# A change to a kernel

A Trainium2 kernel in raw Bass. Each change is traced through the code before it is run; then its result is given, and at the end why.

## The inputs

From the reference program:

~~~python
D_MODEL = 1024
BATCH = 1
SEQ = 512
DEPTH = 2
N_EVEN = (DEPTH + 1) // 2
N_ODD = DEPTH // 2
EPS = 1e-6
D_FF = 2816
N_MEM = 256
XA_HEADS = 4
XA_HEAD_DIM = D_MODEL // XA_HEADS
A_HEADS = 8
A_HEAD_DIM = 64
A_WIDTH = A_HEADS * A_HEAD_DIM
KV_RANK = 256
IDX_HEADS = 8
IDX_DIM = 64
TOPK_MAX = 256
Q_BLOCK = 128
B_WIDTH = D_MODEL - A_WIDTH
B_BLOCKS = 8
B_BLOCK_DIM = B_WIDTH // B_BLOCKS
CONV_W = 4
LRU_C = 8.0
EVEN_SPLITS = (A_WIDTH, KV_RANK, IDX_HEADS * IDX_DIM, IDX_DIM, IDX_HEADS, B_WIDTH, B_WIDTH)
EVEN_IN = sum(EVEN_SPLITS)
GLA_HEADS = 4
GLA_DK = D_MODEL // 2
GLA_DV = D_MODEL
GLA_DKH = GLA_DK // GLA_HEADS
GLA_DVH = GLA_DV // GLA_HEADS
GLA_GATE_RANK = 16
GLA_TAU = 16.0
GLA_CHUNK = 64
ODD_SPLITS = (GLA_DK, GLA_DK, GLA_DV, GLA_GATE_RANK, GLA_DV)
ODD_IN = sum(ODD_SPLITS)
N_FFN1_PRE, N_FFN1_POST, N_MIX_PRE, N_MIX_POST, N_XA_PRE, N_XA_POST, N_MEM_NORM, N_FFN2_PRE, N_FFN2_POST = range(9)
N_NORMS = 9
~~~

The reference program's inputs, by name, type and shape:

~~~text
x: float32 [1, 512, 1024]
mem: float32 [1, 256, 1024]
norms: float32 [2, 9, 1024]
ffn_w_gu: float32 [2, 2, 1024, 5632]
ffn_w_down: float32 [2, 2, 2816, 1024]
xa_w_q: float32 [2, 1024, 1024]
xa_w_kv: float32 [2, 1024, 2048]
xa_w_o: float32 [2, 1024, 1024]
ev_w_in: float32 [1, 1024, 2376]
ev_kv_norm: float32 [1, 256]
ev_w_uk: float32 [1, 256, 512]
ev_w_uv: float32 [1, 256, 512]
ev_conv_w: float32 [1, 4, 512]
ev_conv_b: float32 [1, 512]
ev_w_ra: float32 [1, 8, 64, 64]
ev_b_ra: float32 [1, 8, 64]
ev_w_ri: float32 [1, 8, 64, 64]
ev_b_ri: float32 [1, 8, 64]
ev_lam: float32 [1, 512]
ev_w_out: float32 [1, 1024, 1024]
od_w_in: float32 [1, 1024, 3088]
od_w_g2: float32 [1, 16, 512]
od_b_g: float32 [1, 512]
od_head_norm: float32 [1, 256]
od_w_out: float32 [1, 1024, 1024]
~~~

## The kernel

This version passes the check below. Parts that the changes do not touch are left out, as marked.

~~~python
import math
import numpy as np
import concourse.bass as bass
from concourse import mybir
from contextlib import ExitStack
DM, SEQ, NMEM = 1024, 512, 256
DFF = 2816
P = 128
KT = DM // P
TT = SEQ // P
FT = DFF // P
MT = NMEM // P
EPS = 1e-6
UB = 8
UW = UB * P
# ... lines 16 to 25 left out
SLOTS = 4
LATE = 3
AHEAD = 4
PLAIN = 2
SEVEN = FT - PLAIN
# ... lines 31 to 43 left out
UNITS = {
    "ffn": [("gate_up", 2 * FT), ("down", len(DOWN))],
# ... lines 46 to 64 left out
def trunk(nc, parts, x, mem, wstream, cols, gains, post_gains, mem_gains, head_gain, w_ra, w_ri, w_g2, out):
    f32, f32r = mybir.dt.float32, mybir.dt.float32r
    ALU, ACT, AX = mybir.AluOpType, mybir.ActivationFunctionType, mybir.AxisListType
    U, NU = unit_starts(parts)
    NP = len(parts)
    ctx = ExitStack()
    with ctx:
        def sb(name, shape, dt=f32):
            return ctx.enter_context(nc.sbuf_tensor(name, shape, dt))
        def sem(name):
            return ctx.enter_context(nc.semaphore(name))
# ... lines 76 to 89 left out
        with ExitStack() as early:
            early.enter_context(nc.sbuf_tensor("x_upper", [P, KT, SEQ], f32r))
            w_late_x = early.enter_context(nc.sbuf_tensor("w_late_x", [P, 2, UW], f32r))
        x_both = sb("x_both", [P, 2, KT, SEQ], f32r)
        x_hi, x_lo = x_both[:, 0, :, :], x_both[:, 1, :, :]
        w_raw = sb("w_raw", [P, 2, UW])
        w_hi = sb("w_hi", [P, SLOTS, UW], f32r)
        w_lo = sb("w_lo", [P, SLOTS, UW], f32r)
# ... lines 98 to 106 left out
        with ExitStack() as own:
# ... lines 108 to 112 left out
            w_raw_odd = part_sb("w_raw_odd", [P, 2, UW])
        with ExitStack() as own:
            w_late = [own.enter_context(nc.sbuf_tensor(f"w_late{n}", [P, 2, UW], f32r)) for n in range(LATE)]
        with ExitStack() as own:
# ... lines 117 to 122 left out
            w_late_c = [part_sb("w_late_c0", [P, 2, UW], f32r)]
# ... lines 124 to 136 left out
            w_late_c += [part_sb(f"w_late_c{n}", [P, 2, UW], f32r) for n in range(1, LATE)]
# ... lines 138 to 191 left out
        w_in = [sem(f"w_in{n}") for n in range(4)]
        w_hi_ready = sem("w_hi_ready")
        w_ready = sem("w_ready")
        w_free = sem("w_free")
        cols_in = sem("cols_in")
        x_in = [sem(f"x_in{t}") for t in range(TT)]
        gain_in = sem("gain_in")
        row_in = sem("row_in")
        row_spread = sem("row_spread")
        consts = sem("consts")
        half_ssq = sem("half_ssq")
        full_ssq = sem("full_ssq")
        post_root = sem("post_root")
        pre_root = sem("pre_root")
        h_ready = sem("h_ready")
        h_sq = sem("h_sq")
        xs_ready = sem("xs_ready")
        xT_ready = sem("xT_ready")
        x_hi_ready = sem("x_hi_ready")
        x_ready = sem("x_ready")
        stat_link = sem("stat_link")
        gu_free = sem("gu_free")
        silu_ready = sem("silu_ready")
        act_hi_ready = sem("act_hi_ready")
        xf_ready = sem("xf_ready")
        t_sum = sem("t_sum")
# ... lines 218 to 223 stand in the diff
        kept = sem("kept")
        g_sum = sem("g_sum")
        g_fold = sem("g_fold")
        u_add = sem("u_add")
        u_first = sem("u_first")
        u_sum = sem("u_sum")
        act_ready = sem("act_ready")
        o_full = sem("o_full")
        block_in = [sem(f"block_in{n}") for n in range(3)]
        w_sum = sem("w_sum")
        a_sum = sem("a_sum")
        a_hi = sem("a_hi")
        a_ready = sem("a_ready")
        d_kept = sem("d_kept")
        d_sum = sem("d_sum")
        o_sq = sem("o_sq")
        f_ready = sem("f_ready")
        post_in = sem("post_in")
        p_free = sem("p_free")
        v_ready = sem("v_ready")
        mem_in = sem("mem_in")
        mem_sq = sem("mem_sq")
        mem_root = sem("mem_root")
        mem_n = sem("mem_n")
        memT_ready = sem("memT_ready")
        memT_hi = sem("memT_hi")
# ... lines 250 to 269 left out
        g_names = ["z_full", "z", "abs", "exp", "ln", "G", "e", "qk", "krT", "krt", "att_full", "att", "u_full",
                   "S", "o_full", "osq", "root", "on", "oT", "y", "y_hi", "y_ready", "w2_zero", "w2_in", "w2_hi", "w2_ready", "lr_hi", "gain_in",
# ... lines 272 to 284 left out
        for i, (kind, _, _) in enumerate(parts):
            for seg, k in UNITS[kind]:
                for q in range(k):
                    u = U[i, seg] + q
                    KIND.append(kind)
                    if seg == "gate_up" and q >= 2 * PLAIN:
# ... lines 291 to 309 left out
        for i, (kind, _, _) in enumerate(parts):
            for seg, k in UNITS[kind]:
                for q in range(k):
# ... lines 313 to 317 left out
                    if seg == "gate_up" and q >= 2 * PLAIN:
# ... lines 319 to 333 left out
        def weights(u, at=slice(None)):
            s = SLOT[u]
            if s >= SLOTS:
                place = w_late_x if s == SLOTS + LATE else (w_late_c if KIND[u] == "cross" else w_late)[s - SLOTS]
                return place[:, 0, at], place[:, 1, at]
# ... lines 339 to 378 left out
        def split_hi(act, v):
            act.wait_ge(w_in[RAW[v]], RAW_COUNT[v] * 16)
            if LAST_USE[v] is not None:
                act.wait_ge(w_free, LAST_USE[v] + 3)
            nc.scalar.activation(weights(v)[0], raw(v), ACT.Copy).then_inc(w_hi_ready, 1)
        def split_lo(dve, v):
            dve.wait_ge(w_hi_ready, v + 1)
            wh, wl = weights(v)
            nc.vector.tensor_tensor(wl, raw(v), wh.bitcast(f32), ALU.subtract).then_inc(w_ready, 1)
# ... lines 388 to 397 left out
        def half_slots(i, first, n):
            s, c = (SLOT[U[i, "gate_up"]] + first // 2) % SLOTS, first % 2 * SEQ
            return w_hi[:, s, c:c + n * SEQ], w_lo[:, s, c:c + n * SEQ]
        def pair_raw(par):
            return (w_raw if par == 0 else w_raw_odd)[:, :, :].rearrange("p a b -> p (a b)")
        def sums(par):
            return f[:, 2 * par:2 * par + 2, :].rearrange("p a b -> p (a b)")
        def pair_count(it, par, per, base):
            return it * (2 * per) + (per * par + base)
# ... lines 407 to 410 left out
        def by_tile(place, n):
            return place[:, n, :, :].rearrange("p k (t c) -> p t k c", c=P)
# ... lines 413 to 415 left out
        def pair_in(i, it, par, n):
            u = U[i, "gate_up"] + 2 * PLAIN + 2 * par + n
            return it * 16 + (RAW_COUNT[u] - PLAIN // 2) * 16
# ... lines 419 to 425 left out
        SEVENS = [nffn[i] * SEVEN - PLAIN for i in range(NP)]
# ... lines 427 to 430 left out
        def unit_tile(pe, v, like, dst, xh, xl):
            pe.wait_ge(w_ready, v + 1)
# ... lines 433 to 450 left out
        def stream_units():
            place, at = [], 0
            for i, (kind, _, _) in enumerate(parts):
                if kind == "ffn":
                    place += list(range(at, at + 2 * FT))
                    at += 2 * FT
                    for what, n, k in DOWN:
                        if what == "row":
                            place.append(at + n * (FT // 2) + k)
                        else:
                            place.append(at + block_unit(n, k) if n < 3 else None)
                    at += FT
                else:
                    n = sum(k for _, k in UNITS[kind])
                    place += list(range(at, at + n))
                    at += n
            for i, (kind, _, _) in enumerate(parts):
                if kind == "even":
                    sizes, at = dict(UNITS[kind]), place[U[i, UNITS[kind][0][0]]]
                    for seg in EVEN_STREAM:
                        for q in range(sizes[seg]):
                            place[U[i, seg] + q] = at
                            at += 1
            return place
# ... lines 475 to 512 left out
        def _(sp):
# ... lines 514 to 521 left out
            for i, (kind, _, _) in enumerate(parts):
                for seg, k in UNITS[kind]:
                    for u in range(max(2, U[i, seg]), U[i, seg] + k):
                        if seg == "down":
                            at = DOWN[u - U[i, seg]]
                            if at == ("block", 1, 0):
                                sp.wait_ge(w_free, U[i, "gate_up"] + 2 * PLAIN + 2)
# ... lines 529 to 531 left out
                            elif at == ("row", 1, BT):
                                sp.wait_ge(w_free, U[i, seg] - 2 + 3)
                                for k in range(BU):
                                    if k == 1:
                                        sp.wait_ge(prod, 5 * (SEVENS[i] + FT))
                                    sp.dma_start(AT22[k], block_rows(i, FT // 2 + BU + k)).then_inc(block_in[1], 16)
                            elif at == ("row", 0, BT):
                                sp.wait_ge(w_ready, U[i, seg] + DOWN.index(("block", 7, BU - 1)) + 1)
                                for k in range(BU):
                                    sp.dma_start(AT12[k], block_rows(i, BU + k)).then_inc(block_in[2], 16)
                        if RAW[u] is None:
                            continue
                        if RAW[u] >= 2 and u < U[i, seg] + 2 * PLAIN + 4:
                            sp.wait_ge(w_free, U[i, seg] + 3)
                        else:
                            sp.wait_ge(w_ready, RAW_BEFORE[u] + 1)
# ... lines 548 to 557 left out
        def _(pool):
# ... lines 559 to 565 left out
            def even(i):
# ... lines 567 to 603 left out
                def lower(v):
                    pool.wait_ge(w_hi_ready, v + 1)
                    pool.wait_ge(w_ready, v)
                    wh, wl = weights(v)
                    nc.gpsimd.tensor_tensor(wl, raw(v), wh.bitcast(f32), ALU.subtract).then_inc(w_ready, 1)
# ... lines 609 to 612 left out
                for c in range(LRUT):
                    T, R, Z = f_r[:, c, :], tmp[:, c, :], e_t[:, c % 2, :]
                    pool.wait_ge(e["sig"], LRUT + c + 1)
                    nc.gpsimd.tensor_tensor(e_xc[:, c, :], e_xc[:, c, :], f_i[:, c, :], ALU.mult).then_inc(e["t2"], 1)
                    pool.wait_ge(e["tanh"], c + 1)
                    link(nc.gpsimd.tensor_scalar(R, R, 0.5, 0.5, ALU.mult, ALU.add))
                    link(nc.gpsimd.tensor_tensor(Z, T, R, ALU.mult))
                    link(nc.gpsimd.tensor_tensor(Z, Z, R, ALU.add))
                    link(nc.gpsimd.tensor_scalar(Z, Z, -1.0, 2.0, ALU.mult, ALU.add))
                    link(nc.gpsimd.tensor_tensor(R, R, Z, ALU.mult))
                    pool.wait_ge(e["t2"], c + 1)
                    nc.gpsimd.tensor_scalar(f_i[:, c, :], R, 2.0, -1.0, ALU.mult, ALU.add).then_inc(e["bv"], 1)
                    if c < 2:
                        lower(U[i, "q"] + 1 + c + AHEAD)
                def poly(c):
                    G, Z = e_gate[:, c, :], e_t[:, c % 2, :]
                    pool.wait_ge(p_free, PT0[i, "gate"] + c + 3)
                    if c >= 2:
                        pool.wait_ge(e["gelu"], c - 1)
                    link(nc.gpsimd.tensor_tensor(Z, G, G, ALU.mult))
                    link(nc.gpsimd.tensor_scalar(Z, Z, 0.044715, 1.0, ALU.mult, ALU.add))
                    nc.gpsimd.tensor_tensor(Z, Z, G, ALU.mult).then_inc(e["poly"], 1)
                poly(0)
                poly(1)
                for c in range(LRUT):
                    pool.wait_ge(e["sqrt"], c + 1)
                    link(nc.gpsimd.tensor_tensor(tmp[:, c, :], e_root[c], tmp[:, c, :], ALU.mult))
                    nc.gpsimd.tensor_tensor(e_xc[:, c, :], tmp[:, c, :], e_xc[:, c, :], ALU.mult)\
                        .then_inc(e["prod"], 1)
                poly(2)
                poly(3)
            def ffn(i):
                s0 = SEVENS[i]
                def up_second(it, par):
                    pool.wait_ge(kept, pair_count(it, par, 4, 4 * s0 + 4))
                    nc.gpsimd.tensor_tensor(K5, K5, K3, ALU.add).then_inc(u_add, 1)
                    pool.wait_ge(u_add, pair_count(it, par, 1, s0 + 1))
                    k5 = tmp[:, 0:1, :]
                    nc.gpsimd.tensor_tensor(act_tile(it, par)[:, 1:2, :], k5[:, :, 0:HB], k5[:, :, HB:SEQ], ALU.add)\
                        .then_inc(u_sum, 1)
# ... lines 653 to 662 stand in the diff
                pool.wait_ge(gs["keep"], 1)
                nc.gpsimd.memset(g_keep[:, :].rearrange("p (c t) -> p c t", t=P)[:, :, 0:1], 0.0)\
                    .then_inc(gs["keep"], 1)
                nc.gpsimd.memset(g_mask[:, :], 1.0).then_inc(gs["mask"], 1)
                pool.wait_ge(gs["mask"], 1)
                nc.gpsimd.affine_select(out=g_mask[:, :], in_=g_mask[:, :], compare_op=ALU.is_ge, fill=0.0, base=0,
                                        pattern=[[1, P]], channel_multiplier=-1).then_inc(gs["mask"], 1)
                nc.gpsimd.memset(g_att[:, :, :], 0.0).then_inc(gs["zero"], 1)
            for i in range(NP):
                if i > 0 and parts[i][0] in ("even", "gla"):
                    pool.wait_ge(h_ready, TT * i)
                if parts[i][0] == "ffn":
                    ffn(i)
                elif parts[i][0] == "even":
                    even(i)
                elif parts[i][0] == "gla":
                    gla(i)
        @block.scalar
        def _(act):
            nc.scalar.dma_start(gain_row, gains[0:1, :]).then_inc(row_in, 16)
            nc.scalar.dma_start(col[:, :], cols).then_inc(cols_in, 16)
            act.sem_inc(p_free, 2)
            def post_square(i, hf, t):
                u0, nu = OUT[i]
                if t < TT - 1:
                    act.wait_ge(o_full, (TT - 1) * (2 * i + hf) + t + 1)
# ... lines 689 to 794 left out
                    whole(1, (1,))
                    upper(2)
                    whole(2)
                    upper(3)
                    whole(3)
                if i == 0:
                    act.wait_ge(cols_in, 16)
                if i + 1 < NP:
                    act.wait_ge(xs_ready, TT * (i + 1))
                    if parts[i][0] not in ("even", "ffn"):
                        next_gain(i)
                return upper
            def ffn(i):
                n0, u0, s0, d0 = nffn[i] * FT, U[i, "gate_up"], SEVENS[i], U[i, "down"]
                act.preload_act_table(ACT.Silu)
                def silu(j):
                    act.wait_ge(w_free, u0 + 2 * j + 4)
                    if j >= 2:
                        act.wait_ge(gu_free, n0 + j + 1)
                    nc.scalar.activation(tmp[:, j % 2, :], bank(2 * (j % 2)), ACT.Silu).then_inc(silu_ready, 1)
                def t_upper(n):
                    act.wait_ge(t_sum, 4 * nffn[i] + n + 1)
                    nc.scalar.activation(by_tile(t_hi, n), xf_tiles(n), ACT.Copy).then_inc(t_hi_ready, 1)
                def plain_upper(it, par):
                    act.wait_ge(w_in[2 * par + 1], pair_in(i, it, par, 0))
                    nc.scalar.activation(half_slots(i, 0, 2)[0], pair_raw(par)[:, UW:2 * UW], ACT.Copy)\
# ... lines 821 to 827 stand in the diff
                    nc.scalar.activation(half_slots(i, 6, 1)[0], pair_raw(par)[:, SEQ:UW], ACT.Copy)\
                        .then_inc(w_hi_ready, 1)
                def keep(it, par, place, src, n):
                    act.wait_ge(prod, pair_count(it, par, 5, 5 * s0 + (1, 2, 3, 4)[n]))
                    if n < 2:
                        act.wait_ge(g_sum, pair_count(it, par, 2, 2 * s0 + 1 + n))
                    else:
                        act.wait_ge(gu_free, n0 + PLAIN + 2)
                        act.wait_ge(u_sum, pair_count(it, par, 1, s0 + 2))
                    nc.scalar.activation(place, bank(SETS[par][src]), ACT.Copy).then_inc(kept, 1)
                def pair_silu(it, par):
                    act.wait_ge(g_fold, pair_count(it, par, 1, s0 + 1))
                    nc.scalar.activation(g_both, g_both, ACT.Silu).then_inc(silu_ready, 1)
                def period(it, par):
                    nxt = (it + par, 1 - par)
                    keep(it, par, K1, 0, 0)
                    act.wait_ge(w_free, pair_count(it, par, 2, u0 + 3))
                    plain_upper(*nxt)
                    keep(it, par, K2, 0, 1)
                    keep(it, par, K5, 1, 2)
                    sum_upper(*nxt, 0)
                    keep(it, par, K3, 0, 3)
                    act.wait_ge(prod, pair_count(it, par, 5, 5 * s0 + 5))
                    sum_upper(*nxt, 1)
                    act.wait_ge(w_free, pair_count(it, par, 2, u0 + 4))
                    last_upper(1 - par)
                    pair_silu(it, par)
                first = (PLAIN // 2, 0)
# ... lines 856 to 869 left out
                with act.Fori(PLAIN // 2, FT // 2 - 1) as it:
                    period(it, 0)
                    period(it, 1)
                period(FT // 2 - 1, 0)
                it, par = FT // 2 - 1, 1
                act.wait_ge(gu_free, n0 + BT + 2)
                act.wait_ge(s_ready, pair_count(it, 0, 2, 2 * s0 + 2))
# ... lines 877 to 879 left out
                split_hi(act, d0)
                keep(it, par, K2, 0, 1)
                keep(it, par, K5, 1, 2)
                split_hi(act, d0 + 1)
                keep(it, par, K3, 0, 3)
                act.wait_ge(prod, 5 * (s0 + FT))
                split_hi(act, d0 + 2)
                pair_silu(it, par)
                act.wait_ge(w_free, d0 + 2)
                act.wait_ge(gu_free, n0 + 2 * BT + 2)
                form_upper(i, 2)
                split_hi(act, d0 + 3)
# ... lines 892 to 898 left out
            def down_upper(i, p):
# ... lines 900 to 909 left out
                nc.scalar.activation(weights(v)[0].rearrange("p (a b) -> p a b", b=HB), T_PLACE[n][k],
                                     ACT.Copy).then_inc(w_hi_ready, 1)
            def down(i):
                d0, n0 = U[i, "down"], nffn[i] * FT
                act.preload_act_table(ACT.Sqrt)
                act.wait_ge(w_free, d0 + 2)
                act.wait_ge(a_sum, 4 * nffn[i] + A_SUMS[5])
                form_upper(i, 5)
                for p in range(len(DOWN)):
# ... lines 919 to 921 left out
                    elif p == 6:
                        act.wait_ge(w_free, d0 + DOWN.index(("block", 2, BU - 1)) + 3)
# ... lines 924 to 951 left out
                    for q in SPLITS.get(p, ()):
                        if q < len(DOWN):
                            down_upper(i, q)
                        elif d0 + q < NU:
                            split_hi(act, d0 + q)
# ... lines 957 to 1315 left out
        def _(dve):
# ... lines 1317 to 1349 left out
            def norm(i):
# ... lines 1351 to 1369 left out
                def lower(t):
                    for b in range(2):
                        dve.wait_ge(x_hi_ready, 2 * TT * i + 2 * t + b + 1)
                        xh = x_hi[:, 4 * b:4 * b + 4, t * P:(t + 1) * P]
                        nc.vector.tensor_tensor(x_lo[:, 4 * b:4 * b + 4, t * P:(t + 1) * P],
                                                turn_bank(i, t, b).rearrange("p (k c) -> p k c", k=4),
                                                xh.bitcast(f32), ALU.subtract).then_inc(x_ready, 1)
# ... lines 1377 to 1437 left out
                for t in range(TT - 1):
                    post(NP, t)
                    update(NP, t)
                post(NP, TT - 1)
                update(NP, TT - 1, slice(0, SEQ))
                update(NP, TT - 1, slice(SEQ, 2 * SEQ))
            def ffn(i):
                n0, u0, s0, d0 = nffn[i] * FT, U[i, "gate_up"], SEVENS[i], U[i, "down"]
                def t_form(n, a, op, b):
                    dve.wait_ge(t_sum, 4 * nffn[i] + n) if n else dve.wait_ge(xf_ready, 2 * TT * (nffn[i] + 1))
                    nc.vector.tensor_tensor(xf_block(n), a, b, op).then_inc(t_sum, 1)
                def t_lower(n):
                    dve.wait_ge(t_hi_ready, 4 * nffn[i] + n + 1)
                    nc.vector.tensor_tensor(by_tile(t_lo, n), xf_tiles(n), by_tile(t_hi, n).bitcast(f32), ALU.subtract)\
                        .then_inc(t_ready, 1)
                def mul(j):
                    dve.wait_ge(silu_ready, n0 + j + 1)
                    nc.vector.tensor_tensor(act_raw[:, j, :], bank(2 * (j % 2) + 1), tmp[:, j % 2, :], ALU.mult)\
                        .then_inc(gu_free, 1)
                def first_sums(it, par, place=None):
                    R, S = pair_raw(par), sums(par) if place is None else place
                    for n in range(2):
                        dve.wait_ge(w_in[2 * par + 1 - n], pair_in(i, it, par, n))
                    nc.vector.tensor_tensor(S[:, SEQ:3 * SEQ].rearrange("p (a b) -> p a b", a=2),
                                            R[:, 0:SEQ].rearrange("p (a b) -> p a b", a=1).to_broadcast([P, 2, SEQ]),
                                            R[:, SEQ:3 * SEQ].rearrange("p (a b) -> p a b", a=2), ALU.subtract)\
# ... lines 1464 to 1477 stand in the diff
                    nc.vector.tensor_tensor(wl, pair_raw(par)[:, UW:2 * UW], wh.bitcast(f32), ALU.subtract)\
                        .then_inc(w_ready, 1)
                def sum_lower(it, par, n, place=None):
                    S = sums(par) if place is None else place
                    dve.wait_ge(s_hi_ready, pair_count(it, par, 2, 2 * s0 + 1 + n))
                    wh, wl = half_slots(i, 2 + 2 * n, 2)
                    nc.vector.tensor_tensor(wl, S[:, n * UW:(n + 1) * UW], wh.bitcast(f32), ALU.subtract)\
                        .then_inc(s_ready, 1)
                def last_lower(it, par):
                    dve.wait_ge(w_hi_ready, pair_count(it, par, 2, u0 + 2))
                    wh, wl = half_slots(i, 6, 1)
                    nc.vector.tensor_tensor(wl, pair_raw(par)[:, SEQ:UW], wh.bitcast(f32), ALU.subtract)\
                        .then_inc(w_ready, 1)
                def gate_first(it, par):
                    dve.wait_ge(kept, pair_count(it, par, 4, 4 * s0 + 1))
                    dve.wait_ge(w_free, pair_count(it, par, 2, u0 + 3))
                    dve.wait_ge(gu_free, pair_count(it, par, 1, n0 + 2))
                    nc.vector.tensor_tensor(g_parts[:, 0, :], bank(SETS[par][2]), K1, ALU.add).then_inc(g_sum, 1)
                def gate_second(it, par):
                    dve.wait_ge(prod, pair_count(it, par, 5, 5 * s0 + 5))
                    nc.vector.tensor_tensor(g_parts[:, 1, :], bank(SETS[par][1]), K2, ALU.add).then_inc(g_sum, 1)
                def up_first(it, par):
                    dve.wait_ge(w_free, pair_count(it, par, 2, u0 + 4))
                    b = SETS[par][0]
                    nc.vector.tensor_reduce(act_tile(it, par)[:, 0, :], bank(b).rearrange("p (a c) -> p c a", a=2),
                                            AX.X, ALU.add).then_inc(u_first, 1)
                def pair_product(it, par):
                    up_first(it, par)
                    pair_mul(it, par)
                def pair_mul(it, par):
                    dve.wait_ge(silu_ready, pair_count(it, par, 1, n0 + 1))
                    dve.wait_ge(u_sum, pair_count(it, par, 1, s0 + 3))
                    dve.wait_ge(u_first, pair_count(it, par, 1, s0 + 1))
                    tile = act_tile(it, par)
                    nc.vector.tensor_tensor(tile, tile, g_both, ALU.mult).then_inc(gu_free, 1)
                def period(it, par, front):
                    nxt = (it + par, 1 - par)
                    front()
# ... lines 1516 to 1522 stand in the diff
                    sum_lower(*nxt, 1)
                    last_lower(*nxt)
                first = (PLAIN // 2, 0)
                def weight_sums():
                    first_sums(*first, first_place)
                    second_sum(*first, first_place)
                    third_sum(*first, first_place)
                if i > 0:
                    weight_sums()
                t_form(0, xf_part(0, 1), ALU.subtract, xf_part(0, 0))
                t_form(1, xf_part(1, 1), ALU.add, xf_part(0, 1))
                t_form(2, xf_part(1, 1), ALU.add, xf_part(0, 0))
                t_form(3, xf_part(1, 0), ALU.subtract, xf_part(1, 1))
                if i == 0:
                    weight_sums()
                plain_lower(*first)
                mul(0)
                t_lower(2)
                t_lower(0)
                sum_lower(*first, 0, first_place)
                t_lower(1)
                sum_lower(*first, 1, first_place)
                t_lower(3)
                last_lower(*first)
                mul(1)
                dve.wait_ge(t_ready, 4 * (nffn[i] + 1))
                it, par = first
# ... lines 1550 to 1556 stand in the diff
                sum_lower(it, 1, 1)
                last_lower(it, 1)
                with dve.Fori(PLAIN // 2, FT // 2 - 1) as it:
                    period(it, 1, lambda: pair_product(it, 0))
                    period(it + 1, 0, lambda: pair_product(it, 1))
                it = FT // 2 - 1
                pair_product(it, 0)
                dve.wait_ge(s_ready, pair_count(it, 1, 2, 2 * s0 + 2))
                form_lower(i, 1)
                dve.wait_ge(prod, 5 * (s0 + FT) - 4)
                dve.wait_ge(block_in[0], 16 * BU * (nffn[i] + 1))
                first_t(i, 0)
                split_lo(dve, d0)
                dve.wait_ge(gu_free, n0 + FT + 1)
                gate_first(it, 1)
                first_t(i, 1)
                split_lo(dve, d0 + 1)
                gate_second(it, 1)
                first_t(i, 2)
                split_lo(dve, d0 + 2)
                up_first(it, 1)
                pair_mul(it, 1)
                dve.wait_ge(gu_free, n0 + FT + 2)
                nc.vector.tensor_tensor(a_raw(5), a_block(1, 0), a_block(1, 1), ALU.add).then_inc(a_sum, 1)
                form_lower(i, 2)
                split_lo(dve, d0 + 3)
                down(i)
            def form_lower(i, n):
                dve.wait_ge(a_hi, a_count(i, n))
                hi, lo = a_form(n)
                nc.vector.tensor_tensor(lo, a_raw(n), hi.bitcast(f32), ALU.subtract).then_inc(a_ready, 1)
            def first_t(i, k):
                v = U[i, "down"] + k
                dve.wait_ge(w_in[RAW[v]], RAW_COUNT[v] * 16)
                nc.vector.tensor_tensor(T_PLACE[5][k], AT12[k],
                                        raw(v).rearrange("p (a b) -> p a b", b=HB), ALU.subtract).then_inc(w_sum, 1)
            def down_lower(i, p):
                v = U[i, "down"] + p
                what, n, k = DOWN[p]
                if what == "row" or n < 3:
                    split_lo(dve, v)
                    return
                dve.wait_ge(w_hi_ready, v + 1)
                wh, wl = (w.rearrange("p (a b) -> p a b", b=HB) for w in weights(v))
                nc.vector.tensor_tensor(wl, T_PLACE[n][k], wh.bitcast(f32), ALU.subtract).then_inc(w_ready, 1)
            def down(i):
                d0 = U[i, "down"]
                def t_second():
                    dve.wait_ge(block_in[1], 16 * BU * (nffn[i] + 1))
                    dve.wait_ge(w_ready, d0 + DOWN.index(("block", 5, BU - 1)) + 1)
                    for k in range(BU):
                        t = T_PLACE[6][k]
                        nc.vector.tensor_tensor(t, AT22[k], t, ALU.subtract).then_inc(w_sum, 1)
                def t_third():
                    for k in range(BU):
                        t = T_PLACE[7][k]
                        nc.vector.tensor_tensor(t, AT22[k], t, ALU.subtract).then_inc(w_sum, 1)
                def t_fourth():
                    dve.wait_ge(block_in[2], 16 * BU * (nffn[i] + 1))
                    dve.wait_ge(w_ready, d0 + DOWN.index(("block", 6, BU - 1)) + 1)
                    for k in range(BU):
                        t = T_PLACE[4][k]
                        nc.vector.tensor_tensor(t, AT12[k], t, ALU.subtract).then_inc(w_sum, 1)
# ... lines 1620 to 1622 left out
                for p in range(len(DOWN)):
                    if p == 0:
                        form_lower(i, 5)
                    elif p == 2:
                        dve.wait_ge(a_sum, 4 * nffn[i] + 1)
                        nc.vector.tensor_tensor(a_raw(7), a_block(0, 0), a_block(1, 0), ALU.subtract).then_inc(a_sum, 1)
                    elif p == 3:
                        dve.wait_ge(a_sum, 4 * nffn[i] + 2)
                        nc.vector.tensor_tensor(a_raw(6), a_raw(5), a_block(0, 0), ALU.subtract).then_inc(a_sum, 1)
# ... lines 1632 to 1642 left out
                    elif p == 11:
                        dve.wait_ge(a_sum, 4 * nffn[i] + 3)
                        dve.wait_ge(a_ready, a_count(i, 2))
                        nc.vector.tensor_tensor(a_raw(3), a_block(0, 1), a_raw(6), ALU.subtract).then_inc(a_sum, 1)
                    elif p == 12:
                        dve.wait_ge(d_kept, 4 * nffn[i] + 1)
                        dve.wait_ge(w_free, d0 + DOWN.index(("block", 2, BU - 1)) + 3)
# ... lines 1650 to 1658 left out
                    elif p == 23:
                        dve.wait_ge(d_kept, 4 * nffn[i] + 4)
                        dve.wait_ge(w_free, d0 + DOWN.index(("block", 3, BU - 1)) + 3)
# ... lines 1662 to 1669 left out
                    for q in SPLITS.get(p, ()):
                        if q < len(DOWN):
                            down_lower(i, q)
                        elif d0 + q < NU:
                            split_lo(dve, d0 + q)
            def act_lower(i, q):
                dve.wait_ge(act_hi_ready, nffn[i] * ROWS + q - BT + 1)
                nc.vector.tensor_tensor(act_lo[:, 2 * q:2 * q + 2, :], act_raw[:, 2 * q:2 * q + 2, :],
                                        act_hi[:, 2 * q:2 * q + 2, :].bitcast(f32), ALU.subtract).then_inc(act_ready, 1)
# ... lines 1679 to 1689 left out
            def mem_lower(i):
                c = ncross[i + 1]
                for m in range(MT):
                    for b in range(2):
                        dve.wait_ge(memT_hi, 4 * c + 2 * m + b + 1)
                        nc.vector.tensor_tensor(c_mem_lo[:, 4 * b:4 * b + 4, m * P:(m + 1) * P],
                                                bank(4 + 2 * m + b).rearrange("p (k c) -> p k c", k=4),
                                                c_mem_hi[:, 4 * b:4 * b + 4, m * P:(m + 1) * P].bitcast(f32),
                                                ALU.subtract).then_inc(memT_used, 1)
# ... lines 1699 to 1722 left out
            def cross(i, lower):
                c = ncross[i]
                def key_lo(n):
                    dve.wait_ge(k_hi, 2 * c + n + 1)
                    at = slice(4 * n, 4 * n + 4)
                    nc.vector.tensor_tensor(c_k_lo[:, at, :], c_kT[:, at, :], c_k_hi[:, at, :].bitcast(f32),
                                            ALU.subtract).then_inc(k_lo, 1)
                def value_lo(hf):
                    dve.wait_ge(v_hi, 2 * c + hf + 1)
                    at = slice(hf * SEQ, (hf + 1) * SEQ)
                    nc.vector.tensor_tensor(c_v_lo[:, :, at], ps[:, 2 - 2 * hf:4 - 2 * hf, :],
                                            c_v_hi[:, :, at].bitcast(f32), ALU.subtract).then_inc(v_ready, 1)
# ... lines 1735 to 1746 left out
                def query(j):
                    dve.wait_ge(q_hi, KT * c + j + 1)
                    nc.vector.tensor_tensor(c_q_lo[:, j % 4, :], proj_bank(i, PT0[i, "q"] + j),
                                            c_q_hi[:, j % 4, :].bitcast(f32), ALU.subtract).then_inc(p_free, 1)
                    split_lo(dve, U[i, "q"] + j + AHEAD)
                def outs(g):
                    for o in range(2):
                        dve.wait_ge(at_ohi, O0[i] + 2 * g + o + 1)
                        nc.vector.tensor_tensor(c_olo[:, 2 * g + o, :], bank(4 + o),
                                                c_ohi[:, 2 * g + o, :].bitcast(f32), ALU.subtract).then_inc(at_olo, 1)
                for j in range(3):
                    query(j)
                for m in range(N // 2 + 1):
# ... lines 1760 to 1778 left out
                    if m >= 1:
                        for step in (2 * m - 2, 2 * m - 1):
# ... lines 1781 to 1783 left out
                            nc.vector.tensor_tensor(c_p_lo[:, g % 2, :, at],
                                                    bank(2 + step % 2)[:, 0:MT * P]
                                                    .rearrange("p (k c) -> p k c", k=MT),
                                                    c_p_hi[:, g % 2, :, at].bitcast(f32), ALU.subtract)\
# ... lines 1788 to 1791 left out
            def even(i):
# ... lines 1793 to 1858 left out
                for k in range(2):
                    dve.wait_ge(e["ck_hi"], k + 1)
                    nc.vector.tensor_tensor(e_ck_lo[:, k, :], e_ck[:, k, :], e_ck_hi[:, k, :].bitcast(f32),
                                            ALU.subtract).then_inc(e["ck_ready"], 1)
                take(7)
                a0, o0, N = A0[i], O0[i], AH * TT
                def lower_out(n):
# ... lines 1866 to 1868 left out
                    nc.vector.tensor_tensor(x_lo[:, 2 * j:2 * j + 2, at],
                                            bank(4 + n).rearrange("p (k c) -> p k c", k=2),
                                            x_hi[:, 2 * j:2 * j + 2, at].bitcast(f32), ALU.subtract).then_inc(at_olo, 1)
# ... lines 1872 to 1884 left out
                def lower_y(c):
                    dve.wait_ge(e["y_hi"], c + 1)
                    nc.vector.tensor_tensor(x_lo[:, 4 + c, :], e_xc[:, c, :], x_hi[:, 4 + c, :].bitcast(f32),
                                            ALU.subtract).then_inc(e["y_ready"], 1)
                dve.wait_ge(e["tri"], 1)
                sums = e_st[:, 0:16].rearrange("p (s k) -> p s k", k=4)
                for m in range(N // 2 + 1):
                    if m >= 1:
                        z = (2 * m - 2) % 4
                        dve.wait_ge(at_e, a0 + 2 * m)
                        inverse = nc.vector.reciprocal(sums[:, z:z + 2, 3:4], sums[:, z:z + 2, 2:3])
# ... lines 1896 to 1918 left out
                    if m == 0:
                        dve.wait_ge(w_ready, U[i, "q"] + 3 + AHEAD)
# ... lines 1921 to 1941 left out
            def gla(i):
                dve.wait_ge(gs["lr_hi"], 2)
                nc.vector.tensor_tensor(g_lr[32:32 + GR, :], bank(PT0[i, "g_lr"] % 2)[0:GR, :],
                                        g_lr[0:GR, :].bitcast(f32), ALU.subtract).then_inc(p_free, 1)
                dve.wait_ge(gs["w2_hi"], 1)
                nc.vector.tensor_tensor(g_w2[64:64 + GR, :], g_t[64:64 + GR, 0, :], g_w2[64:64 + GR, :].bitcast(f32),
                                        ALU.subtract).then_inc(gs["w2_ready"], 1)
# ... lines 1949 to 1952 left out
                def gate_sums(n):
# ... lines 1954 to 1956 left out
                    link(nc.vector.scalar_tensor_tensor(tmp[:, 1, :], g_kr[:, n, :], 0.0, tmp[:, 0, :],
                                                        ALU.min, ALU.subtract))
# ... lines 1959 to 1962 left out
                    nc.vector.tensor_tensor(tiled, G[:, :, P - 1:P].to_broadcast([P, TT, P]), G, ALU.subtract)\
                        .then_inc(gs["G"], 1)
                    nc.vector.tensor_tensor(tmp[:, 1, :].rearrange("p (c t) -> p c t", t=P), G,
                                            G[:, :, CH - 1:CH].to_broadcast([P, TT, P]), ALU.subtract)\
# ... lines 1967 to 1988 left out
                for w in range(TT * GH):
# ... lines 1990 to 1995 left out
                    if T < TT - 1:
                        dve.wait_ge(gs["u_full"], w + 1)
                        new, up = g_S[:, n, T % 2, :], bank(2 + w % 2)[:, 0:GDV]
                        if T == 0:
                            nc.vector.tensor_copy(new, up).then_inc(gs["S"], 1)
                        else:
                            if n == 0:
                                dve.wait_ge(gs["S"], GH * T)
                            nc.vector.scalar_tensor_tensor(new, g_S[:, n, (T - 1) % 2, :], g_dec[:, n, T:T + 1], up,
                                                           ALU.mult, ALU.add).then_inc(gs["S"], 1)
# ... lines 2006 to 2044 left out
            def gated_lower(T):
                for b in range(2):
                    dve.wait_ge(gs["y_hi"], 2 * T + b + 1)
                    y = tmp[:, 2 * (T % 2) + b, :].rearrange("p (k c) -> p k c", k=4)
                    nc.vector.tensor_tensor(x_lo[:, 4 * b:4 * b + 4, T * P:(T + 1) * P], y,
                                            x_hi[:, 4 * b:4 * b + 4, T * P:(T + 1) * P].bitcast(f32),
                                            ALU.subtract).then_inc(gs["y_ready"], 1)
# ... lines 2052 to 2063 left out
        def _(pe):
# ... lines 2065 to 2082 left out
            def norm(i, banks):
                u0, h0 = U[i, UNITS[parts[i][0]][0][0]], SEQ // 2
                def half_unit(q, hf):
# ... lines 2086 to 2088 left out
                    pe.wait_ge(w_ready, u + 1)
# ... lines 2090 to 2122 left out
            def ffn(i):
                n0, u0 = nffn[i] * FT, U[i, "gate_up"]
                pe.wait_ge(gu_free, n0 + 2)
                norm(i, (0, 1, 2, 3))
                def product(n, dst, start):
                    wh, wl = half_slots(i, n, 1)
# ... lines 2129 to 2136 left out
                def seven(it, par):
                    s0 = SEVENS[i]
                    a, b, c = (bank(n).rearrange("p (a b) -> p a b", a=2) for n in SETS[par])
                    pe.wait_ge(gu_free, pair_count(it, par, 1, n0 + 1))
                    pe.wait_ge(w_ready, pair_count(it, par, 2, u0 + 1))
                    product(0, a, True).then_inc(prod, 1)
                    product(1, c, True).then_inc(w_free, 1)
                    pe.wait_ge(s_ready, pair_count(it, par, 2, 2 * s0 + 1))
                    pe.wait_ge(kept, pair_count(it, par, 4, 4 * s0 + 1))
# ... lines 2146 to 2151 left out
                    pe.wait_ge(s_ready, pair_count(it, par, 2, 2 * s0 + 2))
                    pe.wait_ge(kept, pair_count(it, par, 4, 4 * s0 + 2))
# ... lines 2154 to 2156 left out
                    pe.wait_ge(kept, pair_count(it, par, 4, 4 * s0 + 3))
                    product(5, b, False).then_inc(prod, 1)
                    pe.wait_ge(w_ready, pair_count(it, par, 2, u0 + 2))
                    pe.wait_ge(kept, pair_count(it, par, 4, 4 * s0 + 4))
# ... lines 2161 to 2164 left out
                with pe.Fori(PLAIN // 2, FT // 2) as it:
# ... lines 2166 to 2168 left out
            def down(i):
                d0, n0 = U[i, "down"], nffn[i] * FT
# ... lines 2171 to 2175 left out
                def block_part(n, k, start):
                    v = d0 + DOWN.index(("block", n, k))
                    pe.wait_ge(w_ready, v + 1)
# ... lines 2179 to 2190 left out
                def row_tile(hf, q, t, start, stop):
                    wh, wl = weights(d0 + DOWN.index(("row", hf, q)))
# ... lines 2193 to 2197 left out
                def row(hf, q, tiles, starting=(), ready=None):
                    pe.wait_ge(act_ready, nffn[i] * ROWS + q - BT + 1)
                    pe.wait_ge(w_ready, d0 + DOWN.index(("row", hf, q)) + 1)
                    for t in tiles:
                        if ready is not None:
# ... lines 2203 to 2224 left out
                pe.wait_ge(w_ready, d0 + len(DOWN))
# ... lines 2226 to 2236 left out
            def output(i, seg, nu, src_hi, src_lo, halves=(0, 1), tile_ready=None):
# ... lines 2238 to 2247 left out
                for hf in halves:
# ... lines 2249 to 2251 left out
                    by_tile = 2 if tile_ready is not None and hf == 0 else 0
                    if by_tile:
                        pe.wait_ge(w_ready, u0 + by_tile)
# ... lines 2255 to 2260 left out
                    for q in range(by_tile, nu - late):
                        if parts[i][0] == "ffn":
                            pe.wait_ge(act_ready, nffn[i] * (FT // 2) + q + 1)
                        pe.wait_ge(w_ready, u0 + hf * nu + q + 1)
# ... lines 2265 to 2271 left out
                    if late:
                        pe.wait_ge(w_ready, u0 + (hf + 1) * nu)
# ... lines 2274 to 2295 left out
            def values(i, seg, group, units, off, xh, xl, tiles, b0):
                for q in range(units):
                    v = U[i, seg] + off + q
                    pe.wait_ge(w_ready, v + 1)
# ... lines 2300 to 2318 left out
            def cross(i):
# ... lines 2320 to 2334 left out
                def query(n):
# ... lines 2336 to 2338 left out
                    if half == 0:
                        pe.wait_ge(p_free, q0 + j + 1)
                        pe.wait_ge(w_ready, u + 1)
# ... lines 2342 to 2371 left out
                def pieces(*which):
                    for q, t in which:
                        pe.wait_ge(w_ready, u0 + q + 1)
# ... lines 2375 to 2425 left out
            def even(i):
# ... lines 2427 to 2430 left out
                def blocks(seg, first, n):
                    for q in range(first, first + n):
                        j, b = divmod(q, UB)
                        u, t = U[i, seg] + j, PT0[i, seg] + j
                        if b == 0:
                            pe.wait_ge(p_free, t + 1)
                            pe.wait_ge(w_ready, u + 1)
# ... lines 2438 to 2491 left out
                pe.wait_ge(w_ready, u + 1)
# ... lines 2493 to 2534 left out
                def out_tile(q, t):
                    pe.wait_ge(w_ready, u0 + q + 1)
# ... lines 2537 to 2577 left out
            def gla(i):
# ... lines 2579 to 2604 left out
                def mixed(w):
# ... lines 2606 to 2612 left out
                    if T > 0:
                        pe.wait_ge(gs["S"], w - GH + 1)
# ... lines 2615 to 2617 left out
                for w in range(TT * GH + 1):
                    if w < TT * GH:
# ... lines 2620 to 2626 left out
                        if T < TT - 1:
                            if w >= 2:
                                pe.wait_ge(gs["S"], w - 1)
# ... lines 2630 to 2656 left out
def square_units(w):
    K, N = w.shape
    kb = -(-K // UW) * UB
    padded = np.zeros((kb * P, N), w.dtype)
    padded[:K] = w
    return padded.reshape(kb // UB, UB, P, N // P, P).transpose(3, 0, 2, 1, 4).reshape(-1, P, UW)
# ... lines 2663 to 2666 left out
def row_units(w):
    K, N = w.shape
    return w.reshape(K // (2 * P), 2, P, N // 512, 512).transpose(3, 0, 2, 1, 4).reshape(-1, P, UW)
def weight_stream(a, parts):
    units = []
    for kind, l, k in parts:
        if kind == "ffn":
            gu = square_units(a["ffn_w_gu"][l, k])
            units.append(gu.reshape(2, FT, P, UW).transpose(1, 0, 2, 3).reshape(-1, P, UW))
# ... lines 2676 to 2680 left out
        elif kind == "even":
# ... lines 2682 to 2686 left out
            uk = a["ev_w_uk"][e].reshape(2, P, 4, P).transpose(1, 2, 0, 3).reshape(1, P, UW)
# ... lines 2688 to 2724 left out
~~~

## The check

Each version is built for the chip and then run in the instruction-level simulator with its race detector on. The run must end, and the outputs must be finite and agree with the reference within bounds. A version can fail by a data race, a semaphore race, a deadlock, NaN or inf, wrong values, a read of memory that it has not written, or a refusal by the build. The simulator fills memory that was never written with NaN and refuses most reads of bytes that still belong to an earlier tile. The race detector takes semaphore waits and drains, with what follows from them, as order. Queue order serves between TensorE's matmuls and transposes, except in the row-tile case below; on another engine it does not order a compute instruction's write after an earlier compute instruction's read, whatever the distance. It also counts as data races, when nothing orders them, two engines on one PSUM bank and 32-partition quadrant, reads included; two matmuls from different row tiles of one tiling mode into one bank and quadrant; and two Pool instructions in which different Q7 cores both read or both write the same 16 partitions, the cores being counted from each operand's start partition. A wait on an engine's compute instruction covers its earlier compute instructions. Most reads of SBUF or PSUM bytes last written under another tensor's name are refused, padding included.

## Change 1, to the kernel above

~~~diff
--- before.py
+++ after.py
@@ -218,6 +218,7 @@
         t_hi_ready = sem("t_hi_ready")
         t_ready = sem("t_ready")
         s_sum = sem("s_sum")
+        s_third = sem("s_third")
         s_hi_ready = sem("s_hi_ready")
         s_ready = sem("s_ready")
         prod = sem("prod")
@@ -653,10 +654,21 @@
                 def gate_fold(it, par):
                     pool.wait_ge(g_sum, pair_count(it, par, 2, 2 * s0 + 4))
                     nc.gpsimd.tensor_tensor(g_both, g_both, g_rest, ALU.add).then_inc(g_fold, 1)
-                with pool.Fori(PLAIN // 2, FT // 2) as it:
-                    for par in range(2):
-                        up_second(it, par)
-                        gate_fold(it, par)
+                def third_sum(it, par):
+                    R, S = pair_raw(par), sums(par)
+                    pool.wait_ge(s_sum, pair_count(it, par, 2, 2 * s0 + 2))
+                    nc.gpsimd.tensor_tensor(S[:, 3 * SEQ:4 * SEQ], R[:, UW + SEQ:2 * UW], S[:, 0:SEQ], ALU.subtract)\
+                        .then_inc(s_third, 1)
+                def period(it, par, more=True):
+                    if more:
+                        third_sum(it + par, 1 - par)
+                    up_second(it, par)
+                    gate_fold(it, par)
+                with pool.Fori(PLAIN // 2, FT // 2 - 1) as it:
+                    period(it, 0)
+                    period(it, 1)
+                period(FT // 2 - 1, 0)
+                period(FT // 2 - 1, 1, False)
             def gla(i):
                 nc.gpsimd.memset(g_t[:, 0, :], 0.0).then_inc(gs["w2_zero"], 1)
                 nc.gpsimd.memset(g_keep[:, :], 1.0).then_inc(gs["keep"], 1)
@@ -821,7 +833,10 @@
                         .then_inc(w_hi_ready, 1)
                 def sum_upper(it, par, n, place=None):
                     S = sums(par) if place is None else place
-                    act.wait_ge(s_sum, pair_count(it, par, 3, 3 * s0 + 2 + n))
+                    if n == 0:
+                        act.wait_ge(s_sum, pair_count(it, par, 2, 2 * s0 + 2))
+                    else:
+                        act.wait_ge(s_third, pair_count(it, par, 1, s0 + 1))
                     nc.scalar.activation(half_slots(i, 2 + 2 * n, 2)[0], S[:, n * UW:(n + 1) * UW], ACT.Copy)\
                         .then_inc(s_hi_ready, 1)
                 def last_upper(par):
@@ -1464,14 +1479,14 @@
                         .then_inc(s_sum, 1)
                 def second_sum(it, par, place=None):
                     R, S = pair_raw(par), sums(par) if place is None else place
-                    dve.wait_ge(s_sum, pair_count(it, par, 3, 3 * s0 + 1))
+                    dve.wait_ge(s_sum, pair_count(it, par, 2, 2 * s0 + 1))
                     nc.vector.tensor_tensor(S[:, 0:SEQ], R[:, UW:UW + SEQ], S[:, SEQ:2 * SEQ], ALU.subtract)\
                         .then_inc(s_sum, 1)
-                def third_sum(it, par, place=None):
-                    R, S = pair_raw(par), sums(par) if place is None else place
-                    dve.wait_ge(s_sum, pair_count(it, par, 3, 3 * s0 + 2))
-                    nc.vector.tensor_tensor(S[:, 3 * SEQ:4 * SEQ], R[:, UW + SEQ:2 * UW], S[:, 0:SEQ], ALU.subtract)\
-                        .then_inc(s_sum, 1)
+                def third_sum(it, par, place):
+                    R = pair_raw(par)
+                    dve.wait_ge(s_sum, pair_count(it, par, 2, 2 * s0 + 2))
+                    nc.vector.tensor_tensor(place[:, 3 * SEQ:4 * SEQ], R[:, UW + SEQ:2 * UW], place[:, 0:SEQ],
+                                            ALU.subtract).then_inc(s_third, 1)
                 def plain_lower(it, par):
                     dve.wait_ge(w_hi_ready, pair_count(it, par, 2, u0 + 1))
                     wh, wl = half_slots(i, 0, 2)
@@ -1516,7 +1531,6 @@
                     first_sums(*nxt)
                     second_sum(*nxt)
                     gate_first(it, par)
-                    third_sum(*nxt)
                     plain_lower(*nxt)
                     sum_lower(*nxt, 0)
                     gate_second(it, par)
@@ -1550,7 +1564,6 @@
                 first_sums(it, 1)
                 second_sum(it, 1)
                 gate_first(it, 0)
-                third_sum(it, 1)
                 plain_lower(it, 1)
                 sum_lower(it, 1, 0)
                 gate_second(it, 0)
~~~

### Trace

1. Hunks, in order.
 - `s_third`: a new semaphore.
 - Pool `ffn`: `third_sum(it, par)` is added. It reads `R[:, UW + SEQ:2 * UW]` and `S[:, 0:SEQ]`, and writes `S[:, 3 * SEQ:4 * SEQ]`. The loop becomes `period` calls with a peeled last trip.
 - ACT `sum_upper`: n = 0 waits on `s_sum` at two per pair, n = 1 on `s_third`.
 - DVE `second_sum`: counts move from three to two per pair.
 - DVE `third_sum`: only the `place` form stays, incrementing `s_third`.
 - DVE `period` and the peeled front: the calls to `third_sum` go.

2. Counts of `s_sum`. FT = 22, PLAIN = 2, SEVEN = 20, so `s0` = -2 for the first ffn and 18 for the second. `first_sums` and `second_sum` now give two increments a pair.
 - Pair (1,0): `second_sum` waits for 4 - 4 + 1 = 1, and `sum_upper(…, 0)` for 2.
 - Pair (1,1): 3 and 4.
 - Pair (5,0): 20 - 4 + 1 = 17 and 18. Eight pairs precede it, giving 16, so this fits.
 - Pair (10,1): 39 and 40.
 - Second ffn, pair (1,0): 4 + 36 + 1 = 41, after 40 from the first.
 The counts agree.

3. Counts of `s_third`. DVE gives one for pair (1,0) through `weight_sums`. Pool with `it` = 1 runs `third_sum(1, 1)` and then `third_sum(2, 0)`; with `it` = 9, (9,1) and (10,0). The peeled `period(FT // 2 - 1, 0)` runs (10,1), and the last call has `more=False`. That is 1 + 19 = 20 per ffn. ACT waits for 2 - 2 + 1 = 1 at pair (1,0), 2 at (1,1), 20 at (10,1), and 21 at the second ffn's first pair. Each wait has its own increment.

4. Two engines increment `s_third`; can their increments change places? Pool's first one follows `pool.wait_ge(s_sum, …)` at 4, which is DVE's `second_sum` of (1,1). That instruction stands after `weight_sums` on DVE, and a wait on it covers the earlier instructions. In the other direction, DVE reaches the second ffn after `sum_lower(10,1,1)`, which waits for `s_hi_ready`. That comes from ACT's `sum_upper`, which itself waited for `s_third` 20. The increments are in a chain, so no semaphore race shows here.

5. Does Pool read valid inputs? Its wait is for `second_sum` of the same pair, which writes `S[:, 0:SEQ]`. Before it DVE ran `first_sums`, which waits `w_in` for both raw units. So the DMA data and `S[:, 0:SEQ]` are both ordered before the read. The operands are fp32 in SBUF, all 128 partitions from partition 0, so no PSUM operand reaches Pool and each Q7 core stays on its own 16 partitions. `S` is 2 x 1024 = 4 x 512 elements, so the slice ends at its edge.

6. Does Pool's write to `S[:, 3 * SEQ:4 * SEQ]` hit an old reader? For pair (2,1) the last readers in the same parity are ACT's `sum_upper` and DVE's `sum_lower(1, 1, 1)`. That `sum_lower` precedes DVE's `second_sum` of (2,1), on which Pool waits, and ACT's read precedes the `sum_lower` through `s_hi_ready`. In the forward direction, `second_sum` of (2,1) overwrites `S[:, 0:SEQ]` only after `sum_lower(1, 1, 1)`, which follows `s_third` for (1,1). Both orders on `f` are held.

7. Could the engines block each other? Pool's `third_sum(1, 1)` waits only for `s_sum` 4, which DVE reaches in its peeled front without needing Pool's later work. `up_second(1, 0)` then waits for `kept`, which ACT's `keep(…, K3, …)` reaches before `sum_upper(*nxt, 1)`. Pool has already passed `third_sum` at that point. At (10,1) `more=False` asks for no nonexistent pair. No cycle appears.

8. Who may overwrite the raw data that Pool reads? `R[:, UW + SEQ:2 * UW]` lies in the second raw half. `plain_upper` waits `w_in[2 * par + 1]` with `pair_in(i, it, par, 0)` and reads `pair_raw(par)[:, UW:2 * UW]`; so that half holds the pair's first unit. For (1,1) this is unit `u0 + 6`, in half 1 of `w_raw_odd`.

9. What frees that half for the next load? SP runs `sp.wait_ge(w_ready, RAW_BEFORE[u] + 1)` for later units. By its name and use, `RAW_BEFORE[u]` is the unit formerly in that raw place; its assignment is among the lines left out. For the first unit of (2,1), `u0 + 10`, that gives `w_ready` ≥ `u0 + 7`. The special case `u < U[i, seg] + 2 * PLAIN + 4` stops below `u0 + 8`, so it does not apply.

10. Which instruction brings `w_ready` to `u0 + 7`? `plain_lower(1, 1)` waits `w_hi_ready` at 4 + 2 + u0 + 1 = `u0 + 7` and increments `w_ready` for unit `u0 + 6`. `last_lower` gives the next count. Formerly `third_sum(it, 1)` stood on DVE ahead of `plain_lower(it, 1)`, so this count also covered the read by the third sum.

11. Does `plain_lower(1, 1)` now imply that Pool finished? Its wait is on ACT's `plain_upper`, which ACT issues after `keep(…, K1, …)` and a wait on `w_free`, and before `sum_upper(…, 1)`, the only wait on `s_third`. DVE's earlier `gate_first` waits on `kept`, `w_free` and `gu_free` of that stage, none raised by Pool's `third_sum(1, 1)`. SP's earlier loads wait on still earlier lowers or, in the special case of step 9, on `w_free`. Thus Pool's read and the DMA write of `w_raw_odd` half 1 share only the common predecessor `second_sum`, with nothing between them.

12. The same gap repeats for (2,0) against the load for (3,0) in `w_raw`, and on through the loop. Raw half 0 is different: `last_lower` follows `sum_lower(…, 1)`, hence `s_third`, but Pool does not read that half. The Trainium skill's DMA page says to wait on semaphores for DMA order, and that DMA engines themselves wait on none; the issuing sequencer's wait is the whole protection here.

13. Weighing: counts, increments, `f` and progress close. The reload of the first raw unit is released by `plain_lower`, which no longer covers the reader moved to Pool. The missing order exists on every schedule, even if Pool usually reads first. An unseen definition of `RAW_BEFORE` or an unseen extra wait is the remaining doubt. The forecast is a data race between Pool's `third_sum` and the weight DMA.

Verdict before the run: it fails with a data race (chance of passing: 7 in 100).

### Result

The version failed with a data race.

~~~text
RaceCondition: Single-core race (core 0)
WRITE(w_raw_odd) without proper synchronization with prior op READ(w_raw_odd) which is Pool instruction #12, but this WRITE is only synchronized with Pool instructions through #10. The current op is SDMA packets on HWDGE queue of SP (qSPDynamicHW) engines 0,1,2,3,4,5,6,7,8,9,10,11,12,13,14,15 (#14 on engine 0).
Prior Instruction I-871 :  PL TensorTensor wait:S[s_sum]>=R[Pool_tmp_868] out=[dt.float32@f_set+3584:[[4096, 128], [1, 512]]] in=[dt.float32@w_raw_odd_set+1536:[[2048, 128], [1, 512]], dt.float32@f_set+2048:[[4096, 128], [1, 512]]] op=AluOpType.subtract  update:S[s_third]++1
Current Instruction I-75 :  SP DMACopy wait:S[w_ready]>=7 out=[dt.float32@w_raw_odd_set+1024:[[2048, 128], [1, 1024]]] in=[dt.float32@in_wstream_set+1310720:[[1024, 128], [1, 1024]]] queue=qSPDynamicHW mode=Copy oob_is_err=True cce_op=AluOpType.bypass single_packet=False ant_dge_precooked=True  update:S[w_in3]+=16
~~~

## Trying a fix

Steps 9 to 11 found this. The write I-75 into `w_raw_odd` at +1024 waits only for `w_ready` 7, while I-871 reads +1536 on Pool. `plain_lower` must wait for `s_third`; placed there, the order also reaches step 12's loads and any other user of that count.

~~~diff
--- before.py
+++ after.py
@@ -1489,4 +1489,5 @@
                                             ALU.subtract).then_inc(s_third, 1)
                 def plain_lower(it, par):
+                    dve.wait_ge(s_third, pair_count(it, par, 1, s0 + 1))
                     dve.wait_ge(w_hi_ready, pair_count(it, par, 2, u0 + 1))
                     wh, wl = half_slots(i, 0, 2)
~~~

The new wait is 1 for pair (1,0), 2 for (1,1) and 20 for (10,1), so each `w_ready` from `plain_lower` follows the third sum of its pair. Pool reaches that sum after `second_sum`, which DVE has already issued, and needs nothing from DVE's later work, so no cycle appears. The next `s_third` increment follows later DVE sums. The remaining risk is another race on left-out places that the first message hid. Chance of passing: 88 in 100.

The patched version passed the check.

The run confirms that the wait closes the race and brings no deadlock; it was not run on a chip. The patch cures the fault and keeps the sum on Pool. It gives up part of the overlap: DVE now stands at `plain_lower` until Pool has finished, though only the refill needs that order. A wait on `s_third` in SP before each such load would be narrower, but was not run.

## Why change 1 failed

By the check's rule, a wait on an engine's compute instruction covers that engine's earlier compute instructions, and another engine's only where waits or drains, with what follows from them, order them before it. Before the change `third_sum(it, 1)` stood just ahead of `plain_lower(it, 1)` on DVE, so the count that released the raw half covered the third sum's read as well. After the change, nothing that `plain_lower` waits for comes after that pair's third sum.

A chip could be harmed: the Trainium skill's DMA page puts any semaphore wait on the issuing sequencer, so a slow Pool read could meet the new weights and give wrong sums (not run).

The trace in hindsight. The forecast was right, by the reported cause. Steps 8 to 11 decided it, and they hold: raw half 1, a release at `u0 + 7`, and `plain_lower` no longer standing behind the third sum. Steps 2 and 3 hold too: recounted, the `s_sum` waits of 1, 3, 17, 39 and 41 and the `s_third` waits of 1, 2, 20 and 21 each have their increment.

Step 9 rested on the unprinted assignment of `RAW_BEFORE`. The message bears it out for the reported load, and settles the doubt in step 13 about a further wait for that load. The repeats in step 12 were not shown one by one, since the checker stopped at the first. The patched version passed with the same counts, which fits step 7 on progress.

To carry over. When a reader of a DMA-filled buffer moves to another engine, find the semaphore waits that stand before the refill and check that at least one of them can pass only after the moved read.
